# A change to a kernel

A Trainium2 kernel in raw Bass. Each change is traced through the code before it is run; then its result is given, and at the end why.

## The inputs

From the reference program:

~~~python
D_MODEL = 2048
BATCH = 1
SEQ = 256
DEPTH = 2
CHUNK = 64
EPS = 1e-6
RET_HEADS = 8
RET_DK = 128
RET_DV = 128
RET_QK_WIDTH = RET_HEADS * RET_DK
RET_WIDTH = RET_HEADS * RET_DV
LRU_WIDTH = D_MODEL // 2
LRU_BLOCKS = 8
LRU_BW = LRU_WIDTH // LRU_BLOCKS
CONV_WIDTH = 4
LRU_C = 8.0
HYB_IN = 2 * RET_QK_WIDTH + 2 * RET_WIDTH + 2 * LRU_WIDTH
HYB_OUT = RET_WIDTH + LRU_WIDTH
ROPE_BASE = 10000.0
ATT_HEADS = 32
ATT_KV = 4
ATT_GROUP = ATT_HEADS // ATT_KV
ATT_HD = 64
ATT_QKV = (ATT_HEADS + 2 * ATT_KV) * ATT_HD
WINDOW = 128
WIN_CHUNKS = WINDOW // CHUNK
FF = 4 * D_MODEL
N_EVEN = (DEPTH + 1) // 2
N_ODD = DEPTH // 2
kernel_name = 'hybrid_retention_rglru_swa_sink_trunk'
_drawn_inputs = setup_inputs
def setup_inputs(seed: int = 0) -> dict:
    key = jax.random.key(seed)
    ks = jax.random.split(key, 20)
    f32 = jnp.float32
    nrm = lambda k, shape, scale: jax.random.normal(k, shape, f32) * scale
    u = jax.random.uniform(ks[10], (N_EVEN, LRU_WIDTH), f32, 0.9, 0.999)
    a0 = u ** (1.0 / LRU_C)
    lam = jnp.log(a0) - jnp.log1p(-a0)
    return {
        'x': nrm(ks[0], (BATCH, SEQ, D_MODEL), 1.0),
        'norm_mix_w': 1.0 + nrm(ks[1], (DEPTH, D_MODEL), 0.02),
        'norm_mlp_w': 1.0 + nrm(ks[2], (DEPTH, D_MODEL), 0.02),
        'final_norm_w': 1.0 + nrm(ks[3], (D_MODEL,), 0.02),
        'hyb_w_in': nrm(ks[4], (N_EVEN, D_MODEL, HYB_IN), D_MODEL ** -0.5),
        'ret_norm_w': 1.0 + nrm(ks[5], (N_EVEN, RET_WIDTH), 0.02),
        'lru_conv_w': nrm(ks[6], (N_EVEN, CONV_WIDTH, LRU_WIDTH), CONV_WIDTH ** -0.5),
        'lru_conv_b': nrm(ks[7], (N_EVEN, LRU_WIDTH), 0.01),
        'lru_w_a': nrm(ks[8], (N_EVEN, LRU_BLOCKS, LRU_BW, LRU_BW), LRU_BW ** -0.5),
        'lru_b_a': nrm(ks[9], (N_EVEN, LRU_WIDTH), 0.01),
        'lru_w_x': nrm(ks[11], (N_EVEN, LRU_BLOCKS, LRU_BW, LRU_BW), LRU_BW ** -0.5),
        'lru_b_x': nrm(ks[12], (N_EVEN, LRU_WIDTH), 0.01),
        'lru_lambda': lam,
        'hyb_w_out': nrm(ks[13], (N_EVEN, HYB_OUT, D_MODEL), HYB_OUT ** -0.5),
        'attn_w_qkv': nrm(ks[14], (N_ODD, D_MODEL, ATT_QKV), D_MODEL ** -0.5),
        'attn_sinks': nrm(ks[15], (N_ODD, ATT_HEADS), 0.5),
        'attn_w_out': nrm(ks[16], (N_ODD, ATT_HEADS * ATT_HD, D_MODEL), (ATT_HEADS * ATT_HD) ** -0.5),
        'mlp_w_up': nrm(ks[17], (DEPTH, D_MODEL, FF), D_MODEL ** -0.5),
        'mlp_w_down': nrm(ks[18], (DEPTH, FF, D_MODEL), FF ** -0.5),
    }
def setup_inputs(seed=0):
    import zlib
    import numpy as np
    out = dict(_drawn_inputs(seed))
    spreads = {}
    factors = {'norm_mix_w': 2.779,
     'final_norm_w': 8.704,
     'ret_norm_w': 6.304,
     'lru_conv_b': 3.024,
     'lru_b_a': 64.0,
     'lru_b_x': 64.0,
     'attn_sinks': 64.0,
     'norm_mlp_w': 8.0}
    for name, (base, spread) in spreads.items():
        noise = np.random.default_rng([zlib.crc32(name.encode()), seed]).standard_normal(out[name].shape)
        drawn = base * np.exp(spread * noise) if base else spread * noise
        out[name] = __import__('jax').numpy.asarray(drawn.astype(out[name].dtype))
    for name, factor in factors.items():
        out[name] = (out[name] * factor).astype(out[name].dtype)
    return out
~~~

## The kernel

This version passes the check below. Parts that the changes do not touch are left out, as marked.

~~~python
from contextlib import ExitStack
import numpy as np
import concourse.bass as bass
from concourse import mybir
from concourse.alu_op_type import AluOpType as ALU
ACT = mybir.ActivationFunctionType
F32 = mybir.dt.float32
F32R = mybir.dt.float32r
AX_X = mybir.AxisListType.X
P = 128
QUAD = 32
QUADRANTS = P // QUAD
D_MODEL = 2048
SEQ = 256
TT = SEQ // P
KT = D_MODEL // P
NB = 512
COLS = D_MODEL // NB
FF = 4 * D_MODEL
CHUNKS = FF // D_MODEL
CHUNK = 64
# ... lines 22 to 25 left out
LRU_BLOCKS = 8
LG = LRU_BLOCKS // 2
# ... lines 28 to 32 left out
KV = 4
# ... lines 34 to 38 left out
HALVES = 8
RING = 4
AHEAD = 4
MIX_IN = [("xb", 0), ("gate", 0), ("q", 0), ("k", 0), ("v", 0), ("g", 0),
          ("xb", 1), ("gate", 1), ("q", 1), ("k", 1), ("v", 1), ("g", 1)]
MIX_COL = {"q": 0, "k": 2, "v": 4, "g": 6, "xb": 8, "gate": 10}
RESIDUAL = [("res", j) for j in range(COLS)]
def mlp_blocks(last_kind):
    blocks = []
    for c in range(CHUNKS):
        blocks += [("up", j) for j in range(COLS)]
        blocks += [(last_kind if c == CHUNKS - 1 else "down", j) for j in range(COLS)]
    return blocks
BLOCKS = (MIX_IN + RESIDUAL + mlp_blocks("res")
          + [("kv", 0)] + [("aq", g) for g in range(KV)] + RESIDUAL + mlp_blocks("fin"))
NBLK = len(BLOCKS)
MIX_OUT0 = len(MIX_IN)
MLP0 = MIX_OUT0 + COLS
QKV0 = MLP0 + 2 * CHUNKS * COLS
ATT_OUT0 = QKV0 + 1 + KV
MLP1 = ATT_OUT0 + COLS
PERIOD = 2 * COLS
NORM_OF = [0] * MIX_OUT0 + [None] * COLS + [1] * 32 + [2] * (1 + KV) + [None] * COLS + [3] * 32
BY_ACT = {"xb", "gate", "q", "k", "v", "g", "kv", "aq", "up"}
TURNED = {"xb", "gate", "q", "k", "g", "kv", "aq", "up", "res"}
BY_QUADRANT = {"up", "res"}
# ... lines 65 to 88 stand in the diff
        out.append(out[-1] + (each if kind in kinds else 0))
    return out
INIT_HALVES = 2 * COLS
N_EVAC_ACT = total(BY_ACT, TT)
# ... lines 93 to 100 stand in the diff
    def __init__(self, b, i=None):
        self.b, self.i = b, i
    def plus(self, start, per):
        return start if self.i is None else self.i * per + start
    def halves(self, n):
        return self.plus(self.b * HALVES + n, PERIOD * HALVES)
    def count(self, table, at, more=0):
        x = self.b + at
        per = table[x + PERIOD] - table[x] if self.i is not None else 0
        return self.plus(table[x] + more, per)
def run_slots(engine, body):
    def line(first, last):
        for b in range(first, last):
            body(Slot(b))
    line(0, MLP0 + 1)
    with engine.Fori(0, CHUNKS - 1) as i:
        for b in range(MLP0 + 1, MLP0 + 1 + PERIOD):
            body(Slot(b, i))
    line(MLP0 + 1 + PERIOD * (CHUNKS - 1), MLP1 + 1)
    with engine.Fori(0, CHUNKS - 1) as i:
        for b in range(MLP1 + 1, MLP1 + 1 + PERIOD):
            body(Slot(b, i))
    line(MLP1 + 1 + PERIOD * (CHUNKS - 1), NBLK + 1)
def row_groups(b):
    return [0, 2, 3, 1] if MIX_OUT0 <= b < MIX_OUT0 + COLS else [0, 1, 2, 3]
# ... lines 126 to 136 left out
def build(nc, t):
    ctx = ExitStack()
    with ctx:
# ... lines 140 to 152 left out
        turn = sb("turn", [P, TT, NB])
# ... lines 154 to 162 left out
        soft = sb("soft", [P, 8, LRU_BLOCKS])
        AREA = 12300
        area = sb("area", [P, AREA])
        place = {"at": 0}
        def take(*shape):
            n = int(np.prod(shape))
            at = place["at"]
            place["at"] = at + n
            assert place["at"] <= AREA, (place["at"], AREA)
            v = area[:, at:at + n]
# ... lines 173 to 197 left out
        place["at"] = 0
        kk_t = take(KV, SEQ)
        qq_t = take(PAIRS, SEQ)
        v_att = take(TT, KV * HD)
        v_even = take(2, KV * HD)
        probs = take(TT, GROUP, P)
        probs_t = take(TT, GROUP, P)
        sink = take(KV, GROUP)
# ... lines 206 to 225 left out
        half_used = sem("half_used")
        evac_act = sem("evac_act")
        evac_dve = sem("evac_dve")
        squared = sem("squared")
# ... lines 230 to 232 left out
        turned_hi = sem("turned_hi")
        turned_out = sem("turned_out")
# ... lines 235 to 258 left out
        lru_lo = sem("lru_lo")
# ... lines 260 to 286 left out
        def next_norm(b):
            return {MIX_OUT0: 1, MLP0: 2, ATT_OUT0: 3, MLP1: 4}[
                max(s for s in (MIX_OUT0, MLP0, ATT_OUT0, MLP1) if s <= b)]
        def stationary(b):
            from_b = (MIX_OUT0 <= b < MLP0 or ATT_OUT0 <= b < MLP1
                      or BLOCKS[b][0] == "down" or (b >= MLP0 and BLOCKS[b][0] in ("res", "fin")))
            return (b_hi, b_lo) if from_b else (a_hi, a_lo)
        def target(b):
            kind, j = BLOCKS[b]
            if kind == "up":
                return b_hi, b_lo, COLS * j, None
            if kind == "g":
                return b_hi, b_lo, HG * j, V_RET + HG * j
            return a_hi, a_lo, COLS * j, V_NORM[next_norm(b)] + COLS * j
        block = ctx.enter_context(nc.Block())
        @block.sync
        def _(sp):
            x_dram = t["x"].rearrange("a (t p) d -> p (a t) d", p=P)
            sp.dma_start(ident[:, :], t["ident"]).then_inc(ident_loaded, 16)
            def load_x(j):
                sp.dma_start(x[:, :, j * NB:(j + 1) * NB], x_dram[:, :, j * NB:(j + 1) * NB]).then_inc(x_loaded[j], 16)
            def load(slot, view):
                for q in range(UNITS):
                    b, k = piece(slot.b, 2 * q)
                    if slot.b == 0:
                        load_x(q)
                    else:
                        sp.wait_ge(lo_ready, slot.halves(2 * q + 2 - HALVES))
                    sp.dma_start(raw[:, q], view(row_groups(b)[k // 2], b - slot.b)).then_inc(raw_loaded[q], 16)
            def units(w):
                return w.rearrange("(g k p) (c n) -> c g p k n", p=P, k=KT // UNITS, n=NB)
            w_in = units(t["hyb_w_in"][0])
            for b, (kind, j) in enumerate(MIX_IN):
                load(Slot(b), lambda g, d: w_in[MIX_COL[kind] + j, g])
            w_out = units(t["hyb_w_out"][0])
            for j in range(COLS):
                load(Slot(MIX_OUT0 + j), lambda g, d: w_out[j, g])
            def load_mlp(layer, first):
                up = units(t["mlp_w_up"][layer])
                down = t["mlp_w_down"][layer].rearrange(
                    "(c g k p) (j n) -> c j g p k n", p=P, k=KT // UNITS, g=UNITS, n=NB)
                with sp.Fori(0, CHUNKS - 1) as c:
                    for j in range(COLS):
                        load(Slot(first + j, c), lambda g, d: up[c * COLS + j, g])
                    for j in range(COLS):
                        load(Slot(first + COLS + j, c), lambda g, d: down[c, j + d, g])
                c = CHUNKS - 1
                for j in range(COLS):
                    load(Slot(first + PERIOD * c + j), lambda g, d: up[c * COLS + j, g])
                for j in range(COLS):
                    load(Slot(first + PERIOD * c + COLS + j), lambda g, d: down[c, j, g])
            load_mlp(0, MLP0)
            w_qkv = units(t["attn_w_qkv"][0])
            for n, c in enumerate([KV] + list(range(KV))):
                load(Slot(QKV0 + n), lambda g, d: w_qkv[c, g])
            w_att = units(t["attn_w_out"][0])
            for j in range(COLS):
                load(Slot(ATT_OUT0 + j), lambda g, d: w_att[j, g])
            load_mlp(1, MLP1)
            y_dram = t["out"].rearrange("a (t p) d -> p (a t) d", p=P)
            for j in range(COLS):
                sp.wait_ge(y0_ready, j + 1)
                sp.wait_ge(y1_ready, j + 1)
                sp.dma_start(y_dram[:, :, j * NB:(j + 1) * NB], x[:, :, j * NB:(j + 1) * NB]).then_inc(stored, 16)
            sp.wait_ge(stored, 16 * COLS)
        @block.gpsimd
        def _(pool):
            nc.gpsimd.memset(xb_t[:, :, 0:TAPS - 1], 0.0).then_inc(zeroed, 1)
            rows = [("norm_mlp_w", 0, KT), ("norm_mix_w", 1, 2 * KT), ("norm_mlp_w", 1, 3 * KT)]
            for name, layer, r0 in rows:
                pool.dma_start(vec_rows[r0:r0 + KT, 0, :],
                               t[name][layer].rearrange("(k p) -> k p", p=P)).then_inc(vecs_loaded, 16)
            for name, r0, n in (("ret_norm_w", 0, 8), ("lru_conv_w", 8, 32), ("lru_conv_b", 40, 8),
                                ("lru_b_a", 48, 8), ("lru_b_x", 56, 8), ("lru_lambda", 64, 8)):
                src = t[name][0]
                src = src.rearrange("w (k p) -> (w k) p", p=P) if name == "lru_conv_w" else \
                    src.rearrange("(k p) -> k p", p=P)
                pool.dma_start(vec_rows[r0:r0 + n, 1, :], src).then_inc(vecs_loaded, 16)
            pool.dma_start(rope[:, :, :], t["rope"].rearrange("(t p) d -> p t d", p=P)).then_inc(rope_loaded, 16)
            def load_gate_w(half):
                for m, name in enumerate(("lru_w_a", "lru_w_x")):
                    pool.dma_start(gate_w[:, m], t[name][0, half * LG:(half + 1) * LG].rearrange(
                        "n c d -> c n d")).then_inc(gate_w_loaded, 16)
            def load_decay(half):
                pool.dma_start(decay[:, :, :], t["decay"][half * HG:(half + 1) * HG].rearrange(
                    "h p j -> p h j")).then_inc(decay_loaded, 16)
# ... lines 373 to 380 left out
            for n in range(LRU_BLOCKS):
# ... lines 382 to 386 left out
                pool.wait_ge(turned_out, INIT_HALVES + N_TURNED[1 + 6 * (n // LG) + 1])
# ... lines 388 to 395 left out
            pool.wait_ge(turned_out, INIT_HALVES + N_TURNED[MIX_OUT0])
# ... lines 397 to 400 left out
        def _(act):
            def cut_hi(slot, n):
                d, h = divmod(n, HALVES)
                if slot.b * HALVES + n >= NBLK * HALVES:
                    return
                if h % 2 == 0:
                    act.wait_ge(raw_loaded[h // 2], slot.plus(16 * (slot.b + d + 1), 16 * PERIOD))
                if slot.b * HALVES + n >= RING:
                    act.wait_ge(half_used, slot.halves(n - RING + 1))
                nc.scalar.activation(w_hi[:, h % RING], raw[:, h // 2, 2 * (h % 2):2 * (h % 2) + 2, :],
                                     ACT.Copy).then_inc(hi_ready, 1)
            def turned_parts(hi, kt, scale, n_turned, n_banks, by_quadrant=False):
                act.wait_ge(turned, n_turned)
                src = (turn if by_quadrant else bank)[:, n_banks, :].rearrange("p (k s) -> p k s", k=2)
                if scale is None:
                    nc.scalar.activation(hi[:, kt:kt + 2, :], src, ACT.Copy).then_inc(turned_hi, 1)
                else:
                    nc.scalar.activation(hi[:, kt, :], src[:, 0, :], ACT.Copy, scale=vec(scale))
                    nc.scalar.activation(hi[:, kt + 1, :], src[:, 1, :], ACT.Copy,
                                         scale=vec(scale + 1)).then_inc(turned_hi, 1)
            def square_sums(norm, j):
                for tt in range(TT):
                    if (norm, j, tt) != (0, 0, 0):
                        act.wait_ge(summed, TT * (COLS * norm + j) + tt)
                    nc.scalar.activation(junk[:, :], x[:, tt, j * NB:(j + 1) * NB], ACT.Square,
                                         accum_out=sums[:, norm, tt, j:j + 1]).then_inc(summed, 1)
            def root(norm):
                act.wait_ge(ms_ready, norm + 1)
# ... lines 429 to 435 stand in the diff
                    src = acc[:, b % 2, tt, :]
                    s = rinv[:, norm, tt:tt + 1]
                    if kind == "g":
                        nc.scalar.activation(sig_g[:, tt, :], src, ACT.Sigmoid, scale=s).then_inc(sig_g_done, 1)
                    if kind == "v":
                        ins = nc.scalar.activation(v_tok[:, tt, :], src, ACT.Copy, scale=s)
                    elif kind == "kv":
                        nc.scalar.activation(v_att[:, tt, :], src[:, KV * HD:], ACT.Copy, scale=s)
                        ins = nc.scalar.activation(
                            stage[:, tt, :].rearrange("p (g two d) -> p g two d", g=KV, two=2),
                            src[:, 0:KV * HD].rearrange("p (g d) -> p g d", g=KV).unsqueeze(2)
                            .broadcast_to([P, KV, 2, HD]), ACT.Copy, scale=s)
                    else:
                        ins = nc.scalar.activation(stage[:, tt, :], src, ACT.Relu if kind == "up" else ACT.Copy, scale=s)
                    ins.then_inc(evac_act, 1)
                if kind == "up":
                    for tt in range(TT):
                        act.wait_ge(evac_act, slot.count(N_EVAC_ACT, -1, tt + 1))
                        nc.scalar.activation(stage[:, tt, :], stage[:, tt, :], ACT.Square).then_inc(squared, 1)
            def lru(n, step):
                if step == 5:
                    act.wait_ge(gates_done, n + 1)
                    act.wait_ge(soft_ready, 1)
                    for m, col in enumerate((V_BA, V_BX)):
                        nc.scalar.activation(ri[:, m, :], bank[:, 3, m * SEQ:(m + 1) * SEQ], ACT.Sigmoid,
# ... lines 461 to 464 left out
                    act.wait_ge(sig_done, 2 * n + 1)
                    nc.scalar.activation(a_lru[:, :], ri[:, 0, :], ACT.Exp,
                                         scale=soft[:, 6, n:n + 1]).then_inc(a_done, 1)
                    nc.scalar.activation(th[:, :], ri[:, 0, :], ACT.Tanh,
                                         scale=soft[:, 7, n:n + 1]).then_inc(th_done, 1)
                if step == 7:
                    act.wait_ge(th_safe, n + 1)
                    nc.scalar.activation(th[:, :], th[:, :], ACT.Sqrt).then_inc(root_done, 1)
                if step == 9:
                    act.wait_ge(lru_done, n + 1)
                    nc.scalar.activation(b_hi[:, 8 + n, :], h_lru[:, :], ACT.Copy).then_inc(lru_hi, 1)
            def retention(half, k):
                if k == 4:
                    act.wait_ge(ret_out, half + 1)
                    for tt in range(TT):
                        nc.scalar.activation(o_tok[:, tt, :], bank[:, tt, :], ACT.Copy).then_inc(ret_evac, 1)
                if k == 6:
                    act.wait_ge(ret_ms_ready, half + 1)
                    nc.scalar.activation(ret_ms[:, :], ret_ms[:, :], ACT.Sqrt).then_inc(ret_rms_ready, 1)
            def attention(g, k):
                for tt in range(TT) if k == 3 else ():
                    n = TT * g + tt
                    act.wait_ge(max_done, n + 1)
                    for h in range(GROUP):
                        s = bank[:, 2 - 2 * tt + h // PAIRS, P * (h % PAIRS):P * (h % PAIRS) + P]
# ... lines 490 to 496 stand in the diff
                                         ACT.Copy).then_inc(att_hi, 1)
            def post(slot, k):
                b = slot.b - 1
# ... lines 500 to 511 stand in the diff
                                     slot.count(N_TURNED, -1, INIT_HALVES + m + 1), m, kind in BY_QUADRANT)
                if k == 4 and kind == "res" and j == COLS - 1:
                    root(next_norm(b))
            act.dma_start(vec_rows[0:KT, 0, :],
                          t["norm_mix_w"][0].rearrange("(k p) -> k p", p=P)).then_inc(norm0_loaded, 16)
            act.wait_ge(vecs_ready, 1)
            def x_parts(j):
                for m in range(2):
                    turned_parts(a_hi, COLS * j + 2 * m, COLS * j + 2 * m, 2 * j + m + 1, 2 * (j % 2) + m)
            for j in range(2):
                x_parts(j)
                cut_hi(Slot(0), 2 * j)
                cut_hi(Slot(0), 2 * j + 1)
            def first_slot(k):
                if k in (0, 2):
                    x_parts(2 + k // 2)
                if 3 <= k < 3 + COLS:
                    square_sums(0, k - 3)
                if k == 7:
                    root(0)
            def body(slot):
                for k in range(HALVES):
                    post(slot, k)
                    b = slot.b
# ... lines 536 to 541 left out
                    if slot.i is None and b - 1 >= 0 and b - 1 < NBLK:
                        kind, j = BLOCKS[b - 1]
# ... lines 544 to 547 left out
                        if kind == "aq":
# ... lines 549 to 558 left out
        def _(dve):
# ... lines 560 to 564 left out
            def cut_lo(slot, n):
                h = n % HALVES
                if slot.b * HALVES + n >= NBLK * HALVES:
                    return
                dve.wait_ge(hi_ready, slot.halves(n + 1))
                nc.vector.tensor_tensor(w_lo[:, h % RING], raw[:, h // 2, 2 * (h % 2):2 * (h % 2) + 2, :],
                                        w_hi[:, h % RING].bitcast(F32), ALU.subtract).then_inc(lo_ready, 1)
            def turned_parts(hi, lo, kt, scale, n_split, n_banks, by_quadrant=False):
                dve.wait_ge(turned_hi, n_split)
                src = (turn if by_quadrant else bank)[:, n_banks, :].rearrange("p (k s) -> p k s", k=2)
                if scale is None:
                    nc.vector.tensor_tensor(lo[:, kt:kt + 2, :], src, hi[:, kt:kt + 2, :].bitcast(F32),
                                            ALU.subtract).then_inc(turned_out, 1)
                else:
# ... lines 579 to 582 left out
                    ins.then_inc(turned_out, 1)
# ... lines 584 to 612 left out
            def softplus():
                lam = vecs[:, V_LAM:V_LAM + LRU_BLOCKS]
# ... lines 615 to 630 left out
            def lru(n, step):
                xb = xb_t[:, n % LG, :]
                if step == 2:
                    link(nc.vector.tensor_scalar(xc[:, :], xb[:, 0:SEQ], vec(V_CONV + n), vec(V_CB + n),
                                                 ALU.mult, ALU.add))
                    for tap in range(1, TAPS):
                        ins = nc.vector.scalar_tensor_tensor(
                            xc[:, :], xb[:, tap:tap + SEQ], vec(V_CONV + LRU_BLOCKS * tap + n), xc[:, :],
# ... lines 639 to 657 left out
                if step == 9:
                    dve.wait_ge(lru_hi, n + 1)
                    nc.vector.tensor_tensor(b_lo[:, 8 + n, :], h_lru[:, :], b_hi[:, 8 + n, :].bitcast(F32),
                                            ALU.subtract).then_inc(lru_lo, 1)
# ... lines 662 to 680 left out
                                                 ALU.mult))
            def attention(g, k):
                def scores(tt):
                    return bank[:, 2 - 2 * tt:4 - 2 * tt, :].rearrange("p e (q s) -> p (e q) s", q=PAIRS)
                if k == 0:
                    if g > 0:
                        dve.wait_ge(att_lo, TT * g)
                    nc.vector.memset(scores(0)[0:CHUNK, :, 0:CHUNK], MASKED).then_inc(masked, 1)
                if k in (2, 3):
                    tt = k - 2
                    n = TT * g + tt
                    dve.wait_ge(scores_done, n + 1)
                    dve.wait_ge(late_loaded, 16)
                    link(nc.vector.tensor_reduce(mx[:, tt, :], scores(tt), AX_X, ALU.max))
                    by_e = sink[:, g, :].rearrange("p (q e) -> p e q", e=2)
                    m = mx[:, tt, :].rearrange("p (e q) -> p e q", e=2)
                    link(nc.vector.scalar_tensor_tensor(m, m, SCALE, by_e, ALU.mult, ALU.max))
                    nc.vector.tensor_tensor(den_s[:, tt, :].rearrange("p (e q) -> p e q", e=2), by_e, m, ALU.subtract)
                    nc.vector.tensor_scalar(neg_m[:, tt, :], mx[:, tt, :], -1.0, None,
                                            ALU.mult).then_inc(max_done, 1)
                for tt in range(TT) if k == 3 else ():
                    n = TT * g + tt
                    dve.wait_ge(exp_done, n + 1)
                    link(nc.vector.tensor_tensor(den_i[:, tt, :], den[:, tt, :], den_s[:, tt, :], ALU.add))
                    link(nc.vector.reciprocal(den_i[:, tt, :], den_i[:, tt, :]))
# ... lines 706 to 723 stand in the diff
                    dve.wait_ge(squared, slot.count(N_SQUARED, 0))
                if k == min(at) and kind == "res":
                    dve.wait_ge(evac_dve, slot.count(N_EVAC_DVE, 0))
                src = stage if kind == "up" else x[:, :, j * NB:(j + 1) * NB]
                src = src.rearrange("p t (k f c) -> p t k f c", k=COLS, f=QUADRANTS)
                dst = turn.rearrange("p m (k t a c) -> p t (m k) a c", k=2, t=TT, a=QUADRANTS)
                done = sum(n for tick, n in at.items() if tick < k)
                for n in range(done, done + at[k]):
                    a, f = divmod(n, QUADRANTS)
                    ins = nc.vector.transpose(dst[f * QUAD:(f + 1) * QUAD, :, :, a, :],
                                              src[a * QUAD:(a + 1) * QUAD, :, :, f, :])
                if k == max(at):
                    ins.then_inc(turned, 2)
            def plain_target(kind, j):
                if kind == "xb":
                    return lambda m: xb_t[:, 2 * m:2 * m + 2, TAPS - 1:]
                tile = {"gate": gate_t, "q": q_t, "k": k_t, "kv": kk_t, "aq": qq_t}[kind]
                return lambda m: tile[:, 2 * m:2 * m + 2, :]
            def post(slot, k):
                b = slot.b - 1
# ... lines 744 to 756 stand in the diff
                        rotate()
                    if kind == "g":
                        for tt in range(TT):
                            dve.wait_ge(evac_act, slot.count(N_EVAC_ACT, -1, tt + 1))
                            link(nc.vector.tensor_tensor(turn[:, tt, :], stage[:, tt, :], sig_g[:, tt, :], ALU.mult))
                            nc.vector.tensor_tensor(turn[:, tt, :], turn[:, tt, :], o_tok[:, tt, :],
                                                    ALU.mult).then_inc(gated, 1)
                    if kind == "kv":
                        dve.wait_ge(evac_act, slot.count(N_EVAC_ACT, 0))
                        nc.vector.memset(v_even[0:CHUNK, 0, :], 0.0)
                        nc.vector.tensor_copy(v_even[CHUNK:P, 0, :], v_att[0:CHUNK, 0, :])
                        nc.vector.tensor_copy(v_even[0:CHUNK, 1, :], v_att[CHUNK:P, 0, :])
# ... lines 769 to 775 stand in the diff
                            turned_parts(hi, lo, kt + 2 * m, None if scale is None else scale + 2 * m,
                                         slot.count(N_SPLIT, -1, INIT_HALVES + m + 1), m, kind in BY_QUADRANT)
                        elif kind in PLAIN:
                            dve.wait_ge(turned, slot.count(N_TURNED, -1, INIT_HALVES + m + 1))
# ... lines 780 to 786 stand in the diff
                if k == 5 and kind == "res" and j == COLS - 1:
                    inverse(next_norm(b))
            dve.wait_ge(vecs_turned, 1)
            nc.vector.tensor_copy(vecs[:, 0:KT], bank[:, 3, 0:KT]).then_inc(vecs_ready, 1)
            dve.wait_ge(vecs_ready, 1)
            def x_parts(j):
                for m in range(2):
                    turned_parts(a_hi, a_lo, COLS * j + 2 * m, COLS * j + 2 * m, 2 * j + m + 1, 2 * (j % 2) + m)
            for j in range(2):
                x_parts(j)
                cut_lo(Slot(0), 2 * j)
                cut_lo(Slot(0), 2 * j + 1)
            def first_slot(k):
                if k in (0, 2):
                    x_parts(2 + k // 2)
                if k == 5:
                    dve.wait_ge(vecs_turned, 2)
                    nc.vector.tensor_copy(vecs[:, KT:136], bank[:, 2, KT:136]).then_inc(vecs_ready, 1)
                if k == 7:
                    mean_square(0, TT * COLS)
            def body(slot):
                for k in range(HALVES):
                    post(slot, k)
                    b = slot.b
                    if slot.i is None and b == 0:
# ... lines 812 to 818 left out
                    if slot.i is None and b - 1 >= 0 and b - 1 < NBLK:
                        kind, j = BLOCKS[b - 1]
# ... lines 821 to 824 left out
                        if kind == "aq":
# ... lines 826 to 837 left out
        def _(pe):
            def products(slot, k):
                b, h = piece(slot.b, k)
                hi, lo = stationary(b)
                pe.wait_ge(lo_ready, slot.halves(k + 1))
                for e in range(2):
                    kt = 4 * row_groups(b)[h // 2] + 2 * (h % 2) + e
                    wh, wl = w_hi[:, k % RING, e, :], w_lo[:, k % RING, e, :]
                    first, last = h == 0 and e == 0, h == HALVES - 1 and e == 1
                    for tt in range(TT):
                        xh, xl = (s[:, kt, tt * P:(tt + 1) * P] for s in (hi, lo))
                        a = acc[:, b % 2, tt, :]
                        nc.tensor.matmul(a, xh, wh, start=first, stop=False)
                        nc.tensor.matmul(a, xh, wl, start=False, stop=False)
                        ins = nc.tensor.matmul(a, xl, wh, start=False, stop=last)
                ins.then_inc(half_used, 1)
# ... lines 854 to 862 left out
            def post(slot):
                b = slot.b - 1
                kind, j = BLOCKS[b]
                if kind not in TURNED - BY_QUADRANT:
                    return
                if kind in FROM_STAGE:
                    pe.wait_ge(evac_act, slot.count(N_EVAC_ACT, 0))
# ... lines 870 to 877 left out
                if kind == "aq" and j > 0:
                    pe.wait_ge(att_lo, TT * j)
                pe.wait_ge(turned_out, slot.count(N_TURNED, -1, INIT_HALVES))
                turn_block(src, 0)
            def lru_gates(n):
# ... lines 883 to 886 left out
                if n >= LG - 1:
                    pe.wait_ge(ret_decayed, HG * (1 if n < LRU_BLOCKS - 1 else 2))
# ... lines 889 to 891 left out
            def ret_score(half, h):
                if h == 0:
                    pe.wait_ge(turned_out, INIT_HALVES + N_TURNED[4 + 6 * half])
# ... lines 895 to 901 left out
            def ret_value(half, h):
                if h == 0:
                    pe.wait_ge(evac_act, N_EVAC_ACT[5 + 6 * half])
# ... lines 905 to 912 left out
            def retention(half, k):
                for what, h in {1: [(ret_score, 0), (ret_score, 1)],
                                2: [(ret_value, 0), (ret_score, 2), (ret_value, 1), (ret_score, 3)],
                                3: [(ret_value, 2), (ret_value, 3)]}.get(k, []):
                    what(half, h)
            def att_scores(g, tt):
                if tt == 0:
# ... lines 920 to 922 left out
                    pe.wait_ge(turned_out, INIT_HALVES + N_TURNED[QKV0 + 2 + g])
                for q in range(PAIRS):
                    for e in range(2):
                        for n in (2 * tt, 2 * tt + 1):
                            first = max(n - 1, 0) * CHUNK
                            width = (n + 1) * CHUNK - first
                            rows = slice(e * HD, (e + 1) * HD)
                            ins = nc.tensor.matmul(
                                bank[(n % 2) * CHUNK:(n % 2 + 1) * CHUNK, 2 - 2 * tt + e,
                                     (q + 1) * P - width:(q + 1) * P],
                                qq_t[rows, q, n * CHUNK:(n + 1) * CHUNK],
                                kk_t[rows, g, first:first + width], start=True, stop=True)
                ins.then_inc(scores_done, 1)
            def att_turn(g, tt):
                pe.wait_ge(probs_ready, TT * g + tt + 1)
                for h in range(GROUP):
                    ins = nc.tensor.transpose(
                        bank[:, 2 - 2 * tt + h // PAIRS, P * (h % PAIRS):P * (h % PAIRS) + P],
                        probs[:, tt, h, :], ident[:, :])
                ins.then_inc(probs_turned, 1)
            def att_value(g, tt):
                pe.wait_ge(values_ready, 1)
                pe.wait_ge(probs_t_ready, TT * g + tt + 1)
                o = bank[:, 2 - 2 * tt, :].rearrange("p (q s) -> p q s", q=PAIRS)
                for n in (2 * tt, 2 * tt + 1):
                    v = v_att[:, tt, :] if n % 2 else v_even[:, n // 2, :]
                    qs = slice((n % 2) * CHUNK, (n % 2 + 1) * CHUNK)
                    for e in range(2):
                        ins = nc.tensor.matmul(
                            o[e * HD:(e + 1) * HD, :, qs], v[:, g * HD:(g + 1) * HD],
# ... lines 953 to 962 stand in the diff
            nc.tensor.transpose(bank[:, 3, 0:KT], vec_rows[0:KT, 0, :], ident[0:KT, 0:KT]).then_inc(vecs_turned, 1)
            for j in range(2):
                pe.wait_ge(x_loaded[j], 16)
                if j == 1:
                    pe.wait_ge(vecs_ready, 1)
                turn_block(x[:, :, j * NB:(j + 1) * NB], 2 * j)
            def body(slot):
                b = slot.b
                if b == NBLK:
                    return
                if b >= 2:
                    if BLOCKS[b - 2][0] in BY_ACT:
                        pe.wait_ge(evac_act, slot.count(N_EVAC_ACT, -1))
                    else:
                        pe.wait_ge(evac_dve, slot.count(N_EVAC_DVE, -1))
                if b in STATIONARY_STARTS:
                    pe.wait_ge(turned_out, slot.count(N_TURNED, -1, INIT_HALVES))
# ... lines 980 to 994 stand in the diff
                        pe.wait_ge(vecs_loaded, 144)
                        pe.wait_ge(turned_out, INIT_HALVES)
                        nc.tensor.transpose(bank[:, 2, 0:4 * KT], vec_rows[0:4 * KT, 0, :], ident[0:4 * KT, 0:4 * KT])
                        nc.tensor.transpose(bank[:, 2, 4 * KT:136], vec_rows[0:72, 1, :],
                                            ident[0:72, 0:72]).then_inc(vecs_turned, 1)
                    if b == 0 and k in (1, 3):
                        j = 2 + k // 2
                        pe.wait_ge(x_loaded[j], 16)
                        pe.wait_ge(turned_out, 2 * (j - 1))
# ... lines 1004 to 1010 stand in the diff
                                retention(j, k)
                            if b in LRU_IN_SLOT and k == 4:
                                lru_gates(LRU_IN_SLOT[b])
                            if kind == "aq":
                                attention(j, k)
            run_slots(pe, body)
_INS = ["x", "norm_mix_w", "norm_mlp_w", "final_norm_w", "hyb_w_in", "ret_norm_w", "lru_conv_w", "lru_conv_b",
        "lru_w_a", "lru_b_a", "lru_w_x", "lru_b_x", "lru_lambda", "hyb_w_out", "attn_w_qkv", "attn_sinks",
        "attn_w_out", "mlp_w_up", "mlp_w_down"]
def kernel(**inputs):
    import concourse.bacc as _bacc
    from concourse.bass_utils import run_bass_kernel_spmd as _run
    nc = _bacc.Bacc("TRN2", target_bir_lowering=False, num_devices=1)
    given = {name: np.ascontiguousarray(inputs[name]) for name in _INS}
    given |= {"ident": np.eye(P, dtype=np.float32), "rope": rope_table(), "decay": decay_table()}
    tensors, arrays = {}, {}
    for name, a in given.items():
        arrays[f"in_{name}"] = a
        tensors[name] = nc.dram_tensor(f"in_{name}", a.shape, mybir.dt.from_np(a.dtype), kind="ExternalInput").ap()
    tensors["out"] = nc.dram_tensor("out_y", (1, SEQ, D_MODEL), F32, kind="ExternalOutput").ap()
    build(nc, tensors)
    r = _run(nc, [arrays], core_ids=[0])
    return r.results[0]["out_y"]
~~~

## The check

Each version is built for the chip and then run in the instruction-level simulator with its race detector on. The run must end, and the outputs must be finite and agree with the reference within bounds. A version can fail by a data race, a semaphore race, a deadlock, NaN or inf, wrong values, a read of memory that it has not written, or a refusal by the build. The simulator fills memory that was never written with NaN and refuses most reads of bytes that still belong to an earlier tile.

## Change 1, to the kernel above

~~~diff
--- before.py
+++ after.py
@@ -65,24 +65,27 @@
 SPLIT = {"g", "up", "res"}
 PLAIN = TURNED - SPLIT
 FROM_STAGE = {"xb", "gate", "kv", "aq"}
-TURN_AT = {"aq": 0, "q": 3, "k": 3, "g": 4, "xb": 2, "gate": 2, "kv": 2}
+TURN_AT = {"aq": 0, "q": 4, "k": 4, "g": 4, "xb": 2, "gate": 2, "kv": 2}
 QUADRANTS_AT = {"up": {1: 4, 2: 6, 3: 6}, "res": {1: 4, 2: 6, 3: 6}}
 STATIONARY_STARTS = ({MIX_OUT0, MLP0, QKV0, ATT_OUT0, MLP1}
                      | {m + PERIOD * c + COLS for m in (MLP0, MLP1) for c in range(CHUNKS)})
-DOWN0 = {m + PERIOD * c + COLS for m in (MLP0, MLP1) for c in range(CHUNKS - 1)}
-WOVEN = ([(0, k) for k in range(6)] + [(1, k) for k in range(6)]
-         + [(0, 6), (0, 7), (1, 6), (1, 7)])
+WOVEN = ({MIX_OUT0, QKV0, ATT_OUT0}
+         | {m + COLS * n for m in (MLP0, MLP1) for n in range(2 * CHUNKS)})
+WOVEN_ORDER = ([(0, k) for k in range(6)] + [(1, 0), (1, 1), (0, 6), (0, 7)]
+               + [(1, k) for k in range(2, 8)])
 def piece(b, k):
     for first in (b, b - 1):
-        if first in DOWN0:
-            d, h = WOVEN[HALVES * (b - first) + k]
+        if first in WOVEN:
+            d, h = WOVEN_ORDER[HALVES * (b - first) + k]
             return first + d, h
     return b, k
+def late(b):
+    return 2 if b in WOVEN else 0
 LRU_IN_SLOT = {2: 0, 3: 1, 4: 2, 5: 3, 8: 4, 9: 5, 10: 6, 11: 7}
+LRU_BEFORE = {2: 4, 4: 6, 5: 8}
 def lru_steps(b, k):
     return [(LRU_IN_SLOT[b - d], d * HALVES + k) for d in (1, 0) if b - d in LRU_IN_SLOT]
-def att_late(g):
-    return int(g < KV - 1)
+ATT_LATE = 1
 def total(kinds, each):
     out = [0]
     for kind, _ in BLOCKS:
@@ -93,8 +96,8 @@
 N_EVAC_DVE = total({"res", "down", "fin"}, TT)
 N_TURNED = total(TURNED, 2)
 N_SPLIT = total(SPLIT, 2)
-def out_at(kind):
-    return (max(QUADRANTS_AT[kind]) if kind in BY_QUADRANT else TURN_AT[kind]) + 1
+def out_at(kind, b):
+    return (max(QUADRANTS_AT[kind]) if kind in BY_QUADRANT else TURN_AT[kind]) + 1 + late(b)
 N_SQUARED = total({"up"}, TT)
 N_SUMS = total({"res", "fin"}, TT)
 class Slot:
@@ -429,7 +432,7 @@
                 nc.scalar.activation(rms[:, norm, :], ms[:, norm, :], ACT.Sqrt).then_inc(rms_ready, 1)
             def leave(slot, kind, j):
                 b = slot.b - 1
-                act.wait_ge(half_used, slot.halves(0))
+                act.wait_ge(half_used, slot.halves(late(b)))
                 norm = NORM_OF[b]
                 act.wait_ge(rinv_ready, norm + 1)
                 for tt in range(TT):
@@ -490,7 +493,7 @@
                         nc.scalar.activation(probs[:, tt, h, :], s, ACT.Exp, scale=SCALE,
                                              bias=neg_m[:, tt, h:h + 1], accum_out=den[:, tt, h:h + 1])
                     nc.scalar.activation(den_s[:, tt, :], den_s[:, tt, :], ACT.Exp).then_inc(exp_done, 1)
-                for tt in range(TT) if k == 6 + att_late(g) else ():
+                for tt in range(TT) if k == 6 + ATT_LATE else ():
                     act.wait_ge(att_done, TT * g + tt + 1)
                     nc.scalar.activation(b_hi[:, PAIRS * g:PAIRS * (g + 1), tt * P:(tt + 1) * P],
                                          bank[:, 2 - 2 * tt, :].rearrange("p (q s) -> p q s", q=PAIRS),
@@ -500,12 +503,12 @@
                 if b < 0:
                     return
                 kind, j = BLOCKS[b]
-                if k == 0 and kind in BY_ACT:
+                if k == late(b) and kind in BY_ACT:
                     leave(slot, kind, j)
-                if k == 1 and kind in ("res", "fin"):
+                if k == 1 + late(b) and kind in ("res", "fin"):
                     act.wait_ge(evac_dve, slot.count(N_EVAC_DVE, 0))
                     square_sums(next_norm(b), j)
-                if kind in SPLIT and k == out_at(kind):
+                if kind in SPLIT and k == out_at(kind, b):
                     hi, _, kt, scale = target(b)
                     for m in range(2):
                         turned_parts(hi, kt + 2 * m, None if scale is None else scale + 2 * m,
@@ -706,18 +709,18 @@
                     nc.vector.tensor_tensor(probs[:, tt], probs[:, tt],
                                             den_i[:, tt, :].unsqueeze(2).broadcast_to([P, GROUP, P]),
                                             ALU.mult).then_inc(probs_ready, 1)
-                for tt in range(TT) if k == 4 + att_late(g) else ():
+                for tt in range(TT) if k == 4 + ATT_LATE else ():
                     n = TT * g + tt
                     dve.wait_ge(probs_turned, n + 1)
                     nc.vector.tensor_copy(probs_t[:, tt], scores(tt)).then_inc(probs_t_ready, 1)
-                for tt in range(TT) if k == 6 + att_late(g) else ():
+                for tt in range(TT) if k == 6 + ATT_LATE else ():
                     dve.wait_ge(att_hi, TT * g + tt + 1)
                     to = slice(PAIRS * g, PAIRS * (g + 1)), slice(tt * P, (tt + 1) * P)
                     nc.vector.tensor_tensor(b_lo[:, to[0], to[1]],
                                             bank[:, 2 - 2 * tt, :].rearrange("p (q s) -> p q s", q=PAIRS),
                                             b_hi[:, to[0], to[1]].bitcast(F32), ALU.subtract).then_inc(att_lo, 1)
             def turn_quadrants(slot, k, kind, j):
-                at = QUADRANTS_AT[kind]
+                at = {tick + late(slot.b - 1): n for tick, n in QUADRANTS_AT[kind].items()}
                 if k not in at:
                     return
                 if k == min(at) and kind == "up":
@@ -744,13 +747,12 @@
                 if b < 0:
                     return
                 kind, j = BLOCKS[b]
-                late = 6 if b in DOWN0 else 0
-                if k == late and kind in ("res", "down", "fin"):
-                    dve.wait_ge(half_used, slot.halves(late))
+                if k == late(b) and kind in ("res", "down", "fin"):
+                    dve.wait_ge(half_used, slot.halves(late(b)))
                     for tt in range(TT):
                         xs = x[:, tt, j * NB:(j + 1) * NB]
                         nc.vector.tensor_tensor(xs, xs, acc[:, b % 2, tt, :], ALU.add).then_inc(evac_dve, 1)
-                if k == 1:
+                if k == 1 + late(b):
                     if kind in "qk":
                         dve.wait_ge(rope_loaded, 16)
                         dve.wait_ge(evac_act, slot.count(N_EVAC_ACT, 0))
@@ -769,7 +771,7 @@
                         nc.vector.tensor_copy(v_even[CHUNK:P, 1, :], v_att[0:CHUNK, 1, :]).then_inc(values_ready, 1)
                 if kind in BY_QUADRANT:
                     turn_quadrants(slot, k, kind, j)
-                if kind in TURNED and k == out_at(kind):
+                if kind in TURNED and k == out_at(kind, b):
                     for m in range(2):
                         if kind in SPLIT:
                             hi, lo, kt, scale = target(b)
@@ -780,7 +782,7 @@
                             nc.vector.tensor_copy(plain_target(kind, j)(m),
                                                   bank[:, m, :].rearrange("p (k s) -> p k s", k=2)
                                                   ).then_inc(turned_out, 1)
-                if k == 3 and kind == "fin" and j < COLS - 1:
+                if k == 3 + late(b) and kind == "fin" and j < COLS - 1:
                     weigh(j)
                 if k == 3 and kind == "res" and j == COLS - 1:
                     mean_square(next_norm(b), slot.count(N_SUMS, 0, TT * COLS))
@@ -953,10 +955,9 @@
                             probs_t[:, tt, PAIRS * e:PAIRS * (e + 1), qs], start=True, stop=True)
                 ins.then_inc(att_done, 1)
             def attention(g, k):
-                late = att_late(g)
                 for what, tt in {1: [(att_scores, 0)], 2: [(att_scores, 1)],
-                                 4 + late: [(att_turn, 0), (att_turn, 1)],
-                                 5 + late: [(att_value, 0), (att_value, 1)]}.get(k, []):
+                                 4 + ATT_LATE: [(att_turn, 0), (att_turn, 1)],
+                                 5 + ATT_LATE: [(att_value, 0), (att_value, 1)]}.get(k, []):
                     what(g, tt)
             pe.wait_ge(ident_loaded, 16)
             pe.wait_ge(norm0_loaded, 16)
@@ -980,15 +981,18 @@
                 for k in range(HALVES):
                     if b == 0:
                         pe.wait_ge(turned_out, k + 1)
-                    if b == MIX_OUT0 and k in (2, 5):
-                        pe.wait_ge(lru_lo, LRU_BLOCKS - 1 + k // 5)
+                    if b == MIX_OUT0 and k in LRU_BEFORE:
+                        pe.wait_ge(lru_lo, LRU_BEFORE[k])
                     if b == ATT_OUT0 and k == 0:
                         pe.wait_ge(att_lo, TT * (KV - 1))
-                    if b == ATT_OUT0 and k == HALVES - 2:
+                    if b - 1 == ATT_OUT0 and k == 0:
                         pe.wait_ge(att_lo, TT * KV)
-                    if b in STATIONARY_STARTS - DOWN0 and k == HALVES - 2:
-                        pe.wait_ge(turned_out, slot.count(N_TURNED, 0, INIT_HALVES))
-                    if b - 1 in DOWN0 and k == HALVES - 4:
+                    if b in WOVEN and k == HALVES - 2:
+                        if BLOCKS[b - 1][0] in BY_ACT:
+                            pe.wait_ge(evac_act, slot.count(N_EVAC_ACT, 0))
+                        else:
+                            pe.wait_ge(evac_dve, slot.count(N_EVAC_DVE, 0))
+                    if b - 1 in STATIONARY_STARTS and k == 0:
                         pe.wait_ge(turned_out, slot.count(N_TURNED, -1, INIT_HALVES))
                     products(slot, k)
                     if b == 0 and k == 5:
@@ -1004,7 +1008,7 @@
                         turn_block(x[:, :, j * NB:(j + 1) * NB], 2 * (j % 2))
                     if b > 0:
                         kind, j = BLOCKS[b - 1]
-                        if k == TURN_AT.get(kind):
+                        if kind in TURN_AT and k == TURN_AT[kind] + late(b - 1):
                             post(slot)
                         if slot.i is None:
                             if kind == "v":
~~~

### Trace

1. Hunks in order.
 - Tables: `TURN_AT` for q and k goes 3 to 4. `DOWN0` becomes `WOVEN`, a larger set. `WOVEN_ORDER` replaces the old order. `late(b)` is 2 or 0; `LRU_BEFORE` and `ATT_LATE` are new.
 - `out_at(kind, b)` adds `late(b)`.
 - ACT `leave`: waits for `half_used` at `slot.halves(late(b))`.
 - ACT attention: the b_hi copy moves to k == 7 for every g.
 - ACT `post`: leave, square_sums and turned_parts shift by `late(b)`.
 - DVE attention: k 5 and 7 for every g. `turn_quadrants` ticks shift.
 - DVE `post`: residual add, k == 1 work, turned parts and `weigh` shift.
 - PE attention: turn at 5, value at 6.
 - PE body: new waits on lru_lo, att_lo, evac_act/evac_dve and turned_out.
 - PE `post` at `TURN_AT[kind] + late(b - 1)`.
 - No hunk lies in the `@block.sync` function.

2. Numbers. MIX_OUT0 = 12, MLP0 = 16, QKV0 = 48, ATT_OUT0 = 53, MLP1 = 57, NBLK = 89. WOVEN = {12, 48, 53}, {16, 20, ..., 44} and {57, 61, ..., 85}. No two are adjacent. In slot w the pieces are (w,0..5), (w+1,0), (w+1,1). In slot w+1 they are (w,6), (w,7), (w+1,2..7). Each block gets all eight halves, in order, so `first` at h == 0 and `last` at h == 7 frame each accumulation.

3. Does opening acc of block w+1 in slot w hit unread data? Slot 12, k = 6 starts `acc[:, 1]`, last used by block 11 ("g"). The wait is evac_act >= N_EVAC_ACT[12], which counts blocks 0 to 11. ACT leaves block 11 in slot 12 at k = 0, as late(11) = 0. Slot 24 in the loop has BLOCKS[23] = "down" and waits for evac_dve through block 23, with the per-period term. Slot 53 waits for evac_act through block 52. The line `if b in WOVEN and k == HALVES - 2` closes this.

4. Is a woven block read before it is complete? Block 12 ends at slot 13, k = 1, when half_used = 13*8 + 2 = 106. DVE waits `slot.halves(late(b))` = 106 at k == 2. For "up" block 16, ACT waits 17*8 + 2 in slot 17. Complete in both cases.

5. Stationary rows. Slot 12 has row groups [0, 2, 3, 1]. k 2 and 3 read kt 8 to 11 and need lru_lo 4. k 4 reads kt 12, 13 and needs 6. k 5 reads kt 14, 15 and needs 8. LRU_BEFORE gives exactly these. Block 12's group 1 (kt 4 to 7, the second gated half) is read in slot 13 at k = 0, behind turned_out >= 8 + N_TURNED[12], which includes block 11. Slot 16 reads groups 0 to 2 (blocks 12 to 14) after its start wait; group 3 comes in slot 17 after the k == 0 wait through block 15. Slot 20 and slot 21 behave the same with blocks 16 to 19. Slot 53 reads heads of g = 0 to 2 behind att_lo 6; slot 54 waits for 8 before kt 12 to 15. The rows are guarded.

6. Could these waits lock? In slot 12, n = 7 of the LRU reaches step 9 at k = 1 on ACT and DVE. Its gates come from PE in slot 11, k = 4, so PE's k = 5 wait for lru_lo 8 does not need a later PE instruction. Block 11's turn is issued by PE at k = 4 and read by DVE at k = 5, ahead of PE's slot 13 wait. Slot 53: att_turn k = 5, copy k = 5, att_value k = 6, att_hi and att_lo k = 7, then slot 54. The exact calls to cut_hi and cut_lo are left out; with AHEAD = 4 nothing printed closes a cycle.

7. Buffer reuse of `turn` and `stage`. Block 16: leave at slot 17 k 2, quadrants at 3, 4, 5, out at 6. ACT's turned_parts at k 6 waits for `turned`, so the block 17 leave at slot 18 k 0 comes after DVE has read stage. DVE's next write of turn follows its own wait on turned_hi. Block 48: PE turn at slot 49 k 4, DVE out at 5, before aq in slot 50. Block 12's residual path has the same spacing. Ordered.

8. q and k now turn at k = 4 with out at 5. In slots 3, 4, 9 and 10 PE's post uses banks 0 and 1, while the LRU gates read from bank 3. The retention score waits for turned_out. Nothing printed conflicts.

9. Who loads the weights for the moved pieces? SP runs `b, k = piece(slot.b, 2 * q)` and then `view(row_groups(b)[k // 2], b - slot.b)`. Slot 12, q = 3: piece(12, 6) = (13, 0), so the call is view(0, 1). The view there is `lambda g, d: w_out[j, g]` with j = 0, and d is ignored. raw thus receives w_out[0, 0], while the piece needs w_out[1, 0].

10. Does PE take those bytes as block 13? `products` uses the same piece: b = 13, h = 0 and then 1, `a = acc[:, 13 % 2, tt, :]`, kt 0 to 3. Column group 1 gets the products of column group 0's weights. Slot 13, q = 0: piece(13, 0) = (12, 6), view(1, -1) with j = 1 loads w_out[1, 1], and PE adds it to block 12, which needs w_out[0, 1]. Both residual column blocks, 512 columns each, have a quarter of their contraction from the wrong columns.

11. Other callers. `up[c * COLS + j, g]` ignores d at slots 16 and 17, 24 and 25, and so on. `w_qkv[c, g]` ignores it at 48 and 49, mixing kv and the first query group. `w_att[j, g]` ignores it at 53 and 54. The last chunk's `down[c, j, g]` ignores it at 44 and 45, and again at 85 and 86; those were outside DOWN0 before. Only the looped `down[c, j + d, g]` uses d. All indices stay in bounds, every byte of raw is written, and raw_loaded and lo_ready counts are unchanged, so no race, hang or NaN comes of it.

12. Size of the error. w_out columns are independent normal draws, so the swapped quarter gives an error of order one relative to the mixer's contribution in 1024 columns, and the swaps then recur in both MLPs and in attention. Later norms keep values finite. No tolerance would plausibly cover it.

13. Weighing. The synchronisation of the new order holds where printed. The loader's views that drop `d` are certain on every schedule, first met at slot 12. The forecast is finite output that differs from the reference.

Verdict before the run: it gives wrong values (chance of passing: 3 in 100).

### Result

The version failed with a data race.

~~~text
RaceCondition: Single-core race (core 0)
WRITE(turn) without proper synchronization with prior op READ(turn) which is DVE instruction #463, but this WRITE is only synchronized with DVE instructions through #461.
Prior Instruction I-4118 : DVE TensorTensor wait:S[turned_hi]>=R[DVE_tmp_4115] out=[dt.float32r@b_lo_set:[[4096, 128], [1, 512]]] in=[dt.float32@turn_set:[[1024, 128], [1, 512]], dt.float32@b_hi_set:[[4096, 128], [1, 512]]] op=AluOpType.subtract  update:S[turned_out]++1
Current Instruction I-4138 : DVE StreamTranspose wait:S[squared]>=R[DVE_tmp_4135] out=[dt.float32@turn_set:[[1024, 32], [128, 2], [256, 4], [1, 32]]] in=[dt.float32@stage_set:[[1024, 32], [128, 8], [1, 32]]] 
~~~

## Trying a fix

The message names a DVE `turned_parts` subtract, #463, reading `turn`, and a later DVE transpose writing it, ordered only through #461. Its waits on turned_hi and squared fit looped "up" blocks, first 16 and 17. Block 16 now reads `turn` at slot 17, k 6; block 17 rewrites it at slot 18, k 1. Squared there follows half_used 144, hence lo_ready 144, likely cut at slot 17, k 3. Before, with out at k 4, the likely cut_lo recycling chain sufficed; `late(b)` in `out_at` outran it. A repair needs DVE to wait for earlier blocks' turned_out before the first "up" quadrant; "res" already waits on its own later evac_dve. Separately, steps 9 to 11 hold: views dropping `d` load wrong columns, so every woven view must follow it, wrapping kv to the first aq.

~~~diff
--- before.py
+++ after.py
@@ -324,5 +324,5 @@
             w_out = units(t["hyb_w_out"][0])
             for j in range(COLS):
-                load(Slot(MIX_OUT0 + j), lambda g, d: w_out[j, g])
+                load(Slot(MIX_OUT0 + j), lambda g, d: w_out[j + d, g])
             def load_mlp(layer, first):
                 up = units(t["mlp_w_up"][layer])
@@ -331,19 +331,19 @@
                 with sp.Fori(0, CHUNKS - 1) as c:
                     for j in range(COLS):
-                        load(Slot(first + j, c), lambda g, d: up[c * COLS + j, g])
+                        load(Slot(first + j, c), lambda g, d: up[c * COLS + j + d, g])
                     for j in range(COLS):
                         load(Slot(first + COLS + j, c), lambda g, d: down[c, j + d, g])
                 c = CHUNKS - 1
                 for j in range(COLS):
-                    load(Slot(first + PERIOD * c + j), lambda g, d: up[c * COLS + j, g])
+                    load(Slot(first + PERIOD * c + j), lambda g, d: up[c * COLS + j + d, g])
                 for j in range(COLS):
-                    load(Slot(first + PERIOD * c + COLS + j), lambda g, d: down[c, j, g])
+                    load(Slot(first + PERIOD * c + COLS + j), lambda g, d: down[c, j + d, g])
             load_mlp(0, MLP0)
             w_qkv = units(t["attn_w_qkv"][0])
             for n, c in enumerate([KV] + list(range(KV))):
-                load(Slot(QKV0 + n), lambda g, d: w_qkv[c, g])
+                load(Slot(QKV0 + n), lambda g, d: w_qkv[(c + d) % (KV + 1), g])
             w_att = units(t["attn_w_out"][0])
             for j in range(COLS):
-                load(Slot(ATT_OUT0 + j), lambda g, d: w_att[j, g])
+                load(Slot(ATT_OUT0 + j), lambda g, d: w_att[j + d, g])
             load_mlp(1, MLP1)
             y_dram = t["out"].rearrange("a (t p) d -> p (a t) d", p=P)
@@ -726,4 +726,5 @@
                 if k == min(at) and kind == "up":
                     dve.wait_ge(squared, slot.count(N_SQUARED, 0))
+                    dve.wait_ge(turned_out, slot.count(N_TURNED, -1, INIT_HALVES))
                 if k == min(at) and kind == "res":
                     dve.wait_ge(evac_dve, slot.count(N_EVAC_DVE, 0))
~~~

The new wait counts exactly the turned_out increments of blocks before the current one, all issued earlier by DVE, so it orders the old reads before the transposes and cannot lock. The views now load the block that `products` multiplies, with every index in range. The remaining risk is another reuse in a left-out line that relied on the old spacing, such as `weigh` or `rotate`. A pass is more likely than not. Chance of passing: 80 in 100.

The patched version passed the check.

The run confirms that the wait and the six view changes together pass, though the patched version was not run on a chip. The wait cures the race: it is met only when the subtracts that read `turn` have completed. It cannot lock, because it counts only increments that DVE issues earlier. It gives up no part of the weaving. No hunk was run alone, so the view changes are not separately proven. The earlier `cut_lo` spacing was a guess at left-out lines.

## Why change 1 failed

Under this checker, program order on DVE is no ordering: a DVE write needs a wait that leads back to the completion of the earlier DVE read, or an explicit drain between them. Before the change the read came before its tick's `cut_lo`, which the next slot's `hi_ready` wait likely reached through `half_used` and `lo_ready`. The second fault's rule: each weight view must select the block that `piece` names.

On a chip, the Trainium skill's PSUM page calls the queue strict FIFO, and its VectorE page says one intervening op removes even a same-engine read-after-write hazard; several ops lie between here. So likely only the checker objects (not run).

The trace in hindsight. Step 7 failed: "DVE's next write of turn follows its own wait on turned_hi." That wait precedes the read of `turn`; it cannot prove the read complete. The step took program order for synchronisation and never traced a semaphore back from `squared`.

"Block 12's residual path has the same spacing. Ordered." also lacked its reason: "res" is covered by `dve.wait_ge(evac_dve, ...)`, since the residual add follows the read on DVE, while "up" had no such wait.

Steps 9 to 11 name a second fault, the views that ignore `d`. The code supports it and the patched version mends it, but its wrong values were never seen in a run: the race stopped the first check, and the one try mended both faults. Step 13's claim that synchronisation holds was false.

To carry over. When a change moves a read of a shared buffer to a later tick in raw Bass, trace each wait before the next write backwards to the last instruction it proves complete, even on one engine; under this checker a wait ahead of the read does not cover it.
